# A change to a kernel

A Trainium2 kernel in raw Bass. Each change is traced through the code before it is run; then its result is given, and at the end why.

## The inputs

From the reference program:

~~~python
D_MODEL = 1024
BATCH = 1
SEQ = 512
DEPTH = 1
D_RWKV = D_MODEL
RWKV_HEAD = 64
RWKV_HEADS = D_RWKV // RWKV_HEAD
LORA_W = 64
LORA_A = 64
LORA_G = 128
DECAY_SCALE = math.exp(-0.5)
GN_EPS = 64e-5
D_CONV = D_MODEL
CONV_WIDTH = 31
N_EXPERTS = 64
TOP_K = 8
N_GROUPS = 8
TOPK_GROUPS = 4
D_EXPERT = 256
D_SHARED = 256
ROUTED_SCALE = 2.5
MOE_BLOCK = 1024
N_BRANCH = 2
LN_EPS = 1e-5
RW_SPLITS = (D_RWKV, D_RWKV, D_RWKV, LORA_W, LORA_W, LORA_A, LORA_A, LORA_G)
RW_COLS = sum(RW_SPLITS)
P_TOTAL = RW_COLS + 2 * D_CONV + N_BRANCH * D_MODEL
kernel_name = "hybrid_rwkv7_conformer_moe_encoder"
_drawn_inputs = setup_inputs
def setup_inputs(seed: int = 0) -> dict:
    key = jax.random.key(seed)
    ks = iter(jax.random.split(key, 48))
    L, D, E, F, Fs = DEPTH, D_MODEL, N_EXPERTS, D_EXPERT, D_SHARED
    beta = (8.0 * DEPTH) ** -0.25
    nrm = lambda shape, s: jax.random.normal(next(ks), shape, jnp.float32) * s
    uni = lambda shape, lo, hi: jax.random.uniform(next(ks), shape, jnp.float32, lo, hi)
    gain = lambda shape: 1.0 + nrm(shape, 0.05)
    return {
        "x": nrm((BATCH, SEQ, D), 1.0),
        "c": nrm((BATCH, D), 1.0),
        "ada_w": nrm((L, D, 6 * D), 0.5 * D ** -0.5),
        "ada_b": nrm((L, 6 * D), 0.02),
        "w_in": nrm((L, D, P_TOTAL), D ** -0.5),
        "shift_mu": uni((L, 2, RW_COLS), 0.0, 0.5),
        "w0": uni((L, 2, D_RWKV), -5.0, 1.0),
        "w_up": nrm((L, 2, LORA_W, D_RWKV), 0.1),
        "a0": nrm((L, 2, D_RWKV), 0.2),
        "a_up": nrm((L, 2, LORA_A, D_RWKV), 0.5 * LORA_A ** -0.5),
        "g_up": nrm((L, LORA_G, D_RWKV), LORA_G ** -0.5),
        "k_k": 0.85 + nrm((L, D_RWKV), 0.05),
        "k_a": gain((L, D_RWKV)),
        "r_k": nrm((L, RWKV_HEADS, RWKV_HEAD), 0.1),
        "lnx_w": gain((L, D_RWKV)),
        "lnx_b": nrm((L, D_RWKV), 0.02),
        "conv_w": nrm((L, CONV_WIDTH, D_CONV), CONV_WIDTH ** -0.5),
        "conv_b": nrm((L, D_CONV), 0.02),
        "cnorm_w": gain((L, D_CONV)),
        "cnorm_b": nrm((L, D_CONV), 0.02),
        "cpw_w": nrm((L, D_CONV, D), beta * D_CONV ** -0.5),
        "cpw_b": nrm((L, D), 0.02),
        "gate_b": nrm((L, N_BRANCH, D), 0.1),
        "w_o": nrm((L, D, D), beta * D ** -0.5),
        "ln1_w": gain((L, D)),
        "ln1_b": nrm((L, D), 0.02),
        "router_w": nrm((L, D, E), D ** -0.5),
        "router_b": nrm((L, E), 0.01),
        "exp_gate": nrm((L, E, D, F), D ** -0.5),
        "exp_up": nrm((L, E, D, F), D ** -0.5),
        "exp_down": nrm((L, E, F, D), beta * F ** -0.5),
        "sh_gate": nrm((L, D, Fs), D ** -0.5),
        "sh_up": nrm((L, D, Fs), D ** -0.5),
        "sh_down": nrm((L, Fs, D), beta * Fs ** -0.5),
        "ln2_w": gain((L, D)),
        "ln2_b": nrm((L, D), 0.02),
    }
def setup_inputs(seed=0):
    import zlib
    import numpy as np
    out = dict(_drawn_inputs(seed))
    spreads = {}
    factors = {'lnx_b': 2.804, 'conv_b': 2.867, 'cnorm_b': 3.016, 'ln2_b': 2.943, 'cnorm_w': 2.823}
    for name, (base, spread) in spreads.items():
        noise = np.random.default_rng([zlib.crc32(name.encode()), seed]).standard_normal(out[name].shape)
        drawn = base * np.exp(spread * noise) if base else spread * noise
        out[name] = __import__('jax').numpy.asarray(drawn.astype(out[name].dtype))
    for name, factor in factors.items():
        out[name] = (out[name] * factor).astype(out[name].dtype)
    return out
~~~

## The kernel

This version passes the check below. Parts that the changes do not touch are left out, as marked.

~~~python
from contextlib import ExitStack
import math
import concourse.bass as bass
from concourse import mybir
F32 = mybir.dt.float32
I32 = mybir.dt.int32
F32R = mybir.dt.float32r
ALU = mybir.AluOpType
ACT = mybir.ActivationFunctionType
AX_X = mybir.AxisListType.X
P = 128
T = 512
D = 1024
# ... lines 14 to 22 left out
def hold(pool, sem, value, held):
    pool.wait_ge(sem, value)
    pool.sem_inc(held, 1)
# ... lines 26 to 36 left out
    def wait(self, but=0):
# ... lines 38 to 65 left out
    def keep(ap, base, pattern, mult, op=ALU.is_ge):
# ... lines 67 to 108 left out
def modulation_and_norm(nc, g, x, c, ada_w, ada_b, shift_mu, conv_w, conv_b, cnorm_w, cnorm_b, cpw_b, gate_b,
                        w0, a0, k_k, k_a, r_k, lnx_w, lnx_b, w_in):
    with ExitStack() as ctx:
# ... lines 112 to 240 left out
        def _(v):
# ... lines 242 to 246 left out
            v.sem_inc(rows_read, 1)
# ... lines 248 to 257 left out
            v.sem_inc(rows_read, 1)
# ... lines 259 to 320 left out
def tap_plan():
    work = {"ha": 0.7, "r": 1.7, "k": 1.7, "v": 1.7, "lora": 1.7}
    quota, ends, credit, done = [], [], 0.0, 0
    for n in range(N_U):
        credit += 5.45 + (4.0 if n in MOD_AFTER else 0.0) - 1.3 - (work.get(TILES[n - 1][0], 0.0) if n else 2.5)
        there = 2 * CW * (n // 4)
        q = max(0, min(int(credit / 0.67), there - done, KC * CW - done))
        credit = min(credit - 0.67 * q, 4.0)
        quota.append(q)
        done += q
        while len(ends) < KC // 2 and done >= 2 * CW * (len(ends) + 1):
            ends.append(n)
    assert done == KC * CW
    return quota, ends
def projections_and_conv(nc, g, ada_w, ada_b, w_in, cpw_w, w_up, a_up):
    with ExitStack() as ctx:
# ... lines 337 to 368 left out
        names = """w_high w_low tile_done base_done padded taps conv_done mean_done cent sq_done var_done std_done
            lora_in inb_in wst_in lo_tanh kk_done kk_sq ss_done root_done kk_floor kk_rn zw th logw scanned edone
            exps gauss pchain achain keyed rs_done nrm silu h_high h_split mod_done part_done part_read u_split mrow_done mod_out brow_in""".split()
        S = {n: s.sem(n) for n in names}
# ... lines 373 to 436 left out
        def _(pool):
# ... lines 438 to 440 left out
            def decay_and_rate(d):
                pool.wait_ge(S["th"], 2 * d + 2)
                ch(nc.gpsimd.tensor_scalar(tw[d], tw[d], -DS / 2, -DS / 2, ALU.mult, ALU.add))
                pool.sem_inc(S["logw"], 1)
# ... lines 445 to 451 left out
                nc.gpsimd.tensor_tensor(tw[d], Ls[d], tw[d], ALU.subtract).then_inc(S["edone"], 1)
# ... lines 453 to 544 left out
        def _(act):
# ... lines 546 to 601 left out
            def exps(d):
                act.wait_ge(S["edone"], d + 1)
# ... lines 604 to 643 left out
        def _(v):
# ... lines 645 to 696 left out
            def scan(d):
                v.wait_ge(S["logw"], d + 1)
                r = slice(None) if d == 0 else slice(None, None, -1)
                nc.vector.tensor_tensor_scan(Ls[d][:, r], g["cmask"][:], tw[d][:, r], 0.0, ALU.mult, ALU.add).then_inc(S["scanned"], 1)
# ... lines 701 to 711 left out
            for n in range(N + 1):
# ... lines 713 to 730 left out
                    normal()
                if n == E_CONV + 6:
                    v.wait_ge(S["root_done"], 1)
                    ch(nc.vector.tensor_scalar(nrm, nrm, 1e-12, None, ALU.max))
                    nc.vector.reciprocal(nrm, nrm).then_inc(S["kk_rn"], 1)
                if n == E_CONV + 11:
                    scan(0)
                if n == E_CONV + 13:
                    scan(1)
def constants(nc, g):
    with ExitStack() as ctx:
        s = Scope(nc, ctx, "const")
        ms, done = s.sem("ms"), s.sem("done")
        block = ctx.enter_context(nc.Block())
        @block.gpsimd
        def _(pool):
            nc.gpsimd.memset(g["ident"][:], 0.0).then_inc(ms, 1)
            nc.gpsimd.memset(g["cz"][:], 0.0).then_inc(done, 1)
            nc.gpsimd.memset(g["sel"][:, 0:7], 0.0).then_inc(done, 1)
            nc.gpsimd.memset(g["sel"][:, 7:8], 1.0).then_inc(done, 1)
            nc.gpsimd.memset(g["sel"][:, 8:15], 0.0).then_inc(done, 1)
            nc.gpsimd.memset(g["mean1024"][:], 1.0 / D).then_inc(done, 1)
            nc.gpsimd.memset(g["eps"][:, 0:1], LN_EPS).then_inc(done, 1)
            nc.gpsimd.memset(g["eps"][:, 1:2], 64e-5).then_inc(done, 1)
            pool.wait_ge(ms, 1)
            nc.gpsimd.affine_select(out=g["ident"][:], in_=g["ident"][:], compare_op=ALU.not_equal, fill=1.0, base=0,
                                    pattern=[[-1, P]], channel_multiplier=1).then_inc(done, 1)
NCH = T // C
PAIRS = D // P
JOBS = 2 * PAIRS
DS = math.exp(-0.5)
GN_EPS = 64e-5
HALF_C = C // 2
QUAD = NCH // 2
UNITS = 2
QS = 4
RAS = 3
BL = 16
NB = C // BL
HEADS = [slice(h * HD, (h + 1) * HD) for h in range(2)]
CORNER = BL * C + BL
PLANE = 2 * NB * CORNER
IMAGE = NCH * PLANE
FILL = {0: {"A": (("TQ", 0),), "B": (("Z", 1), ("TV", 0), ("Z", 2)), "C": (("Z", 3), ("MV", 0), ("GB", 2)), "D": (("Z", 4), ("TB", 0)),
            "E": (("Z", 5), ("TK", 0), ("GB", 3), ("ZW", 4)), "F": (("Z", 6), ("GK", 1), ("Z", 7)), "G": (("SS", 2),), "H": (("G", 0),),
            "I": ()},
        1: {"A": (("TQ", 0),), "B": (("Z", 1), ("MEAN", -1), ("Z", 2)), "C": (("Z", 3), ("MV", 0), ("KN", 2)), "D": (("Z", 4), ("TB", 0)),
# ... lines 778 to 784 stand in the diff
            n, k, end = J - 1, k, JOBS
        elif name in BY_PAIR:
            n, k, end = J // 2 + k, 0, PAIRS
        else:
            n, k, end = J + k, 0, JOBS
        if 0 <= n < end:
            yield name, n, k
def order(d):
    return list(range(NCH)) if d == 0 else list(range(NCH - 1, -1, -1))
class UnitUses:
    def __init__(self):
        self.use, self.of, self.taken = {}, {}, 0
        self.take(FIRST)
        for J in range(JOBS):
            for at in "ABCDE":
                self.take(fills(J, at))
            self.take([("AC", J, 0)])
            self.take(fills(J, "F"))
            self.take([("PR", J, 0)])
            for at in "GHI":
                self.take(fills(J, at))
        self.take([("MEAN", PAIRS - 1, 0), ("VAR", PAIRS - 1, 0), ("DV", PAIRS - 1, 0)])
    def take(self, keys):
        for key in keys:
            if key[0] != "Z":
                self.use[key] = (self.taken % UNITS, self.taken // UNITS)
                self.of[self.use[key]] = key
                self.taken += 1
def rwkv(nc, g, w_up, a_up, g_up):
    plan = UnitUses()
    uses = plan.use
    with ExitStack() as ctx:
        s = Scope(nc, ctx, "rwkv")
        inb = [g["inb0"]] + [s.sb(f"inb{i}", [P, 3, T]) for i in range(1, 3)]
        lo = g["lo"]
        wst = [g["wst0"], s.sb("wst1", [P, 2, P])]
        gst = s.sb("gst", [P, P])
        par, lnx = g["par"], g["lnx"]
        kk = [g["kk0"], s.sb("kk1", [P, T])]
        sq, sq2 = g["sq"], s.sb("sq2", [P, T])
        nrm, rn, dev, rd = (s.sb(n, [P, QUAD, 2]) for n in ("nrm", "rn", "dev", "rd"))
        tw, ta, lw, Ls, Es = (s.sb(n, [P, T]) for n in ("tw", "ta", "lw", "Ls", "Es"))
        eE, eN, eL = (s.sb(n, [P, T]) for n in ("eE", "eN", "eL"))
        kd = g["kd"]
        bb = s.sb("bb", [P, T])
        bon = [s.sb(f"bon{i}", [P, T]) for i in range(3)]
        gbuf = [s.sb(f"gbuf{i}", [P, T]) for i in range(2)]
# ... lines 832 to 845 left out
        W, AC, RP = (s.sb(n, [P, NCH, 2, C]) for n in ("W", "AC", "RP"))
        Sb = s.sb("Sb", [P, 2, C])
        yf, fsq, yn = (s.sb(n, [P, T]) for n in ("yf", "fsq", "yn"))
        fin = [s.sb(f"fin{i}", [P, 2, T]) for i in range(2)]
        mlow, mup, mg, side, eye, sum64, mean64, cmask = (g[n] for n in MASKS)
        unit = [s.ps(f"unit{i}", (P, 2, 512)) for i in range(UNITS)]
        sbank, ybank, tbank, xbank = (s.ps(n) for n in ("sbank", "ybank", "tbank", "xbank"))
        X = xbank[:, 0:BL * BL].rearrange("p (i j) -> p i j", i=BL)
        full = [s.sem(f"full{i}") for i in range(UNITS)]
        free = [s.sem(f"free{i}") for i in range(UNITS)]
        names = """gst_ready kk_sq th logw scanned edone kk_done exps
            bd_ready masks unit_mat zeroed cleared ra_read rat_ready dumped0 dumped1 blocks solved stored landed0 landed1 start_ready u_full u_read t_full tn_ready tt_ready t5a t5d ac_dve
            s_full s_ready ys_done y_full y_read rkk bon_done gm_done cent squared rn_ready rd_ready merged
            vchain pchain achain""".split()
        S = {n: s.sem(n) for n in names}
        in_ready = [s.sem(f"in_ready{i}") for i in range(3)]
        wst_ready, fin_ready = ([s.sem(f"{n}{i}") for i in range(2)] for n in ("wst_ready", "fin_ready"))
        block = ctx.enter_context(nc.Block())
        def rep(ap, n):
            a = ap.unsqueeze(1)
            return a.broadcast_to([P, n] + list(ap.shape[1:]))
        def flat(ap):
            return ap.rearrange("p a t -> p (a t)")
        def wait_full(eng, key):
            u, n = uses[key]
            eng.wait_ge(full[u], n + 1)
            return unit[u]
        def wait_read(eng, key):
            u, n = uses[key]
            eng.wait_ge(free[u], n + 1)
        def now_read(ins, key):
            ins.then_inc(free[uses[key][0]], 1)
        def rows_of(image, d, c):
            return bass.AP(image.tensor, d * IMAGE + c * NB * CORNER, [[C, HD], [PLANE, NCH], [1, C]])
        def corners_of(image, first, n):
            return bass.AP(image.tensor, first * CORNER, [[CORNER, n], [C, BL], [1, BL]])
        def per_head(ap):
            return ap.rearrange("p (h c) -> p h c", h=2)[:, :, 0]
        @block.sync
        def _(sp):
            sp.sem_inc(in_ready[0], 48)
            sp.sem_inc(wst_ready[0], 64)
            def load_inputs(p):
                if p >= 3:
                    wait_full(sp, ("TV", 2 * (p - 3), 0))
                    sp.wait_ge(S["bon_done"], p - 2)
# ... lines 892 to 899 stand in the diff
            def load_gate(p):
                if p >= 1:
                    wait_read(sp, ("G", p - 1, 0))
                sp.dma_start(gst[:], g_up[0, :, p * P:(p + 1) * P]).then_inc(S["gst_ready"], 16)
            def load_fin(p):
                if p >= 2:
                    sp.wait_ge(S["merged"], p - 1)
                sp.dma_start(fin[p % 2][:, 0], g["gate"][0, p]).then_inc(fin_ready[p % 2], 16)
                sp.dma_start(fin[p % 2][:, 1], g["yb"][p]).then_inc(fin_ready[p % 2], 16)
            def from_gram(s, d):
                if d == 0:
                    sp.wait_ge(S["ra_read"], 2 * s + 1)
                    src = RAs[(2 * s) % RAS]
                else:
                    sp.wait_ge(S["rat_ready"], s + 1)
                    src = RAT
                if s >= 1:
                    sp.wait_ge(S["blocks"], 32 * s)
                for c in range(2):
                    sp.dma_start(rows_of(g["gram"], d, c), src[HEADS[c]]).then_inc(S[f"dumped{d}"], 16)
            def blocks_of(s, d):
                sp.wait_ge(S[f"dumped{d}"], 32 * (s + 1))
                if s >= 1:
                    sp.wait_ge(S["solved"], s)
                sp.dma_start(XR[HEADS[d]], corners_of(g["gram"], d * HD, HD)).then_inc(S["blocks"], 16)
            def to_images(s):
                if s == 0:
                    sp.wait_ge(S["cleared"], 64)
                else:
                    sp.wait_ge(S["landed0"], 32 * s)
                    sp.wait_ge(S["landed1"], 32 * s)
                sp.wait_ge(S["solved"], s + 1)
                sp.dma_start(corners_of(g["solved"], 0, P), XS[:]).then_inc(S["stored"], 16)
                sp.wait_ge(S["stored"], 16 * (s + 1))
                if s >= 1:
                    wait_full(sp, ("AC", 2 * (s - 1), 0))
                for c in range(2):
                    sp.dma_start(land[0][HEADS[c]], rows_of(g["solved"], 0, c)).then_inc(S["landed0"], 16)
                if s >= 1:
                    sp.wait_ge(S["u_full"], 4 * s - 1)
# ... lines 940 to 947 stand in the diff
            sp.wait_ge(S["zeroed"], 4)
            for d in range(2):
                for c in range(2):
                    sp.dma_start(rows_of(g["solved"], d, c), Us[0][0][HEADS[c]]).then_inc(S["cleared"], 16)
            load_gate(0)
            load_fin(0)
            load_fin(1)
            to_images(0)
            for p in range(PAIRS - 1):
                if p + 2 < PAIRS:
                    load_inputs(p + 2)
                for d in range(2):
                    from_gram(p + 1, d)
                    blocks_of(p + 1, d)
                if p >= 2:
                    load_fin(p)
                load_gate(p + 1)
                to_images(p + 1)
            load_fin(PAIRS - 1)
        @block.gpsimd
        def _(pool):
            ch = Chain(pool, S["pchain"])
            def v3(ap):
                return ap.rearrange("p (n c) -> p n c", c=C)
            def decay_and_rate(q):
                p, d = divmod(q, 2)
                pool.wait_ge(S["th"], q + 1)
                nc.gpsimd.tensor_scalar(lw[:], tw[:], -DS / 2, -DS / 2, ALU.mult, ALU.add).then_inc(S["logw"], 1)
                ch.mark(nc.gpsimd.tensor_scalar(kd[:, d], ta[:], par[:, p, 5:6], par[:, p, 6:7], ALU.mult, ALU.add))
                ch(nc.gpsimd.tensor_scalar(bb[:], ta[:], 0.5, 0.5, ALU.mult, ALU.add))
                ch(nc.gpsimd.tensor_tensor(kd[:, d], kd[:, d], inb[p % 3][:, 1], ALU.mult))
                pool.wait_ge(S["scanned"], q + 1)
                pool.wait_ge(S["logw"], q + 1)
                nc.gpsimd.tensor_tensor(Es[:], Ls[:], lw[:], ALU.subtract).then_inc(S["edone"], 1)
            def bonus_terms(p):
                if p >= 1:
                    wait_read(pool, ("BO", p - 1, 0))
                ch(nc.gpsimd.tensor_tensor(sq[:], inb[p % 3][:, 0], kd[:, 0], ALU.mult))
                nc.gpsimd.tensor_scalar(sq[:], sq[:], par[:, p, 7:8], None, ALU.mult).then_inc(S["rkk"], 1)
            def keys(q):
                p, d = divmod(q, 2)
                kp, Qq, Kq = kk[p % 2], QR[q % QS], KB[q % QS]
                if d == 0:
                    wait_read(pool, ("KN", p, 0))
                ch(nc.gpsimd.tensor_tensor(bb[:], bb[:], kp[:], ALU.mult))
                if q >= QS:
                    wait_read(pool, ("PR", q - QS, 0))
                pool.wait_ge(S["exps"], q + 1)
                ch.mark(nc.gpsimd.tensor_tensor(Qq[:, 0], v3(kp[:]), v3(eE[:]), ALU.mult))
                ch.mark(nc.gpsimd.tensor_tensor(Kq[:, 1], v3(bb[:]), v3(eN[:]), ALU.mult))
                ch.mark(nc.gpsimd.tensor_tensor(Qq[:, 1], v3(inb[p % 3][:, 0]), v3((eL if d == 0 else eE)[:]), ALU.mult))
                ch(nc.gpsimd.tensor_tensor(Kq[:, 0], v3(kd[:, d]), v3(eN[:]), ALU.mult))
                pool.sem_inc(S["bd_ready"], 1)
            def bonus(p):
                wait_read(pool, ("BO", p, 0))
                ch(nc.gpsimd.tensor_tensor(bon[p % 3][:], bon[p % 3][:], inb[p % 3][:, 2], ALU.mult))
                nc.gpsimd.tensor_scalar(bon[p % 3][:], bon[p % 3][:], lnx[:, 1, p:p + 1], None, ALU.add).then_inc(S["bon_done"], 1)
            def gates(p):
                wait_read(pool, ("G", p, 0))
                pool.wait_ge(fin_ready[p % 2], 32 * (p // 2 + 1))
                nc.gpsimd.tensor_tensor(gbuf[p % 2][:], gbuf[p % 2][:], fin[p % 2][:, 0], ALU.mult).then_inc(S["gm_done"], 1)
            def level_masks():
                for d, (low, high) in enumerate(((mlow, mup), (mup, mlow))):
                    ch.mark(nc.gpsimd.memset(mj[d][:, 1], 0.0))
                    for b in range(2):
                        ch.mark(nc.gpsimd.tensor_scalar(mj[d][:, 0, b], low[:, 4], side[:, b:b + 1], -1.0, ALU.mult, ALU.mult))
                    ch.wait()
                    ch(nc.gpsimd.memset(mj[d][:, 1, d], -1.0))
# ... lines 1016 to 1032 stand in the diff
                if J + 3 < JOBS:
                    decay_and_rate(J + 3)
                if J + 3 < JOBS:
                    keys(J + 3)
                if d == 1:
                    gates(p)
                else:
                    if p + 1 < PAIRS:
                        bonus_terms(p + 1)
                    bonus(p)
        @block.tensor
        def _(pe):
            def begin(key):
                u, n = uses[key]
                if n > 0:
                    pe.wait_ge(free[u], n)
                    name, k, _ = plan.of[u, n - 1]
                    if name == "AC":
                        pe.wait_ge(S["ac_dve"], k + 1)
                return unit[u]
            def end(ins, key):
                ins.then_inc(full[uses[key][0]], 1)
            def mm(out, lhsT, rhs, start=True, stop=True):
                return nc.tensor.matmul(out, lhsT, rhs, start=start, stop=stop)
            def add(out, lhsT, rhs, start):
                return nc.tensor.matmul(out, lhsT, rhs, start=start, stop=True, skip_group_check=True)
            def crossed():
                return [(i, h, c) for i in range(QUAD) for h in range(2) for c in range(2)]
            def low_rank(key):
                q = key[1]
                p, d = divmod(q, 2)
                pe.wait_ge(wst_ready[p % 2], 64 * (p // 2 + 1))
                o = begin(key)
                for h in range(2):
                    ts = slice(h * T // 2, (h + 1) * T // 2)
                    for w in range(2):
                        hs = HEADS[d if w == 0 else 1 - d]
                        ins = mm(o[:, w, ts], wst[p % 2][hs, w], lo[hs, w, ts])
                end(ins, key)
            def norm_kk(key):
                pe.wait_ge(S["kk_sq"], key[1] + 1)
                o = begin(key)
                for b in range(QUAD):
                    ins = mm(o[:, 0, 2 * b:2 * b + 2], sq2[:, b * P:(b + 1) * P], per_head(sum64[:]))
                end(ins, key)
            def mean(key):
                pe.wait_ge(S["y_read"], key[1] + 1)
# ... lines 1080 to 1086 left out
            def spread(key):
                name, p, _ = key
                pe.wait_ge(S["rn_ready" if name == "KN" else "rd_ready"], p if name == "KN" else p + 1)
                o, src = begin(key), rn if name == "KN" else rd
# ... lines 1091 to 1094 left out
            def bonus(key):
                pe.wait_ge(S["rkk"], key[1] + 1)
# ... lines 1097 to 1100 left out
            def gram(key):
                name, q, _ = key
                of = 1 if name == "GB" else 0
                pe.wait_ge(S["bd_ready"], q + 1)
# ... lines 1105 to 1109 left out
            def turn(key):
                name, J, _ = key
                p = J // 2
                if name == "TV":
                    pe.wait_ge(in_ready[p % 3], 48 * (p // 3 + 1))
# ... lines 1115 to 1121 left out
            def values(key):
                _, J, _ = key
                wait_read(pe, ("TV", J - J % 2, 0))
                wait_read(pe, ("GK", J, 0))
# ... lines 1126 to 1160 left out
            def read_out(J):
# ... lines 1162 to 1165 left out
                wait_read(pe, ("GB", J, 0))
# ... lines 1167 to 1205 left out
            def product(key):
                {"TV": turn, "TQ": turn, "TK": turn, "TB": turn, "MV": values, "GB": gram, "GK": gram, "ZW": low_rank, "SS": norm_kk, "BO": bonus,
                 "G": gate, "MEAN": mean, "VAR": variance, "DV": spread, "KN": spread}[key[0]](key)
# ... lines 1209 to 1214 left out
            for key in FIRST:
# ... lines 1216 to 1247 left out
        def _(act):
# ... lines 1249 to 1251 left out
            def squares(p):
                act.wait_ge(in_ready[p % 3], 48 * (p // 3 + 1))
                act.wait_ge(S["bd_ready"], 2 * (p - 1))
                nc.scalar.activation(kk[p % 2][:], inb[p % 3][:, 1], ACT.Copy, scale=par[:, p, 4:5]).then_inc(S["kk_done"], 1)
                nc.scalar.activation(sq2[:], inb[p % 3][:, 1], ACT.Square, scale=par[:, p, 4:5]).then_inc(S["kk_sq"], 1)
            def tanh_parts(key):
                q = key[1]
                p, d = divmod(q, 2)
                act.wait_ge(S["edone"], q)
# ... lines 1261 to 1265 left out
                act.sem_inc(S["th"], 1)
            def exps(q):
                act.wait_ge(S["edone"], q + 1)
# ... lines 1269 to 1274 left out
                act.sem_inc(S["exps"], 1)
            def gram_half(key):
                q = key[1]
                o = wait_full(act, key)[:].rearrange("p h (i a t) -> p h i a t", i=QUAD, a=2)
                nc.scalar.activation(RAs[q % RAS][:].rearrange("p (h i) t -> p h i t", h=2), o[:, :, :, 0], ACT.Copy).then_inc(S["ra_read"], 1)
            def last_level(J):
                act.wait_ge(S["t_full"], 2 * J + 2)
                d = J % 2
                rows, cs = slice(d * HALF_C, (d + 1) * HALF_C), slice((1 - d) * HALF_C, (2 - d) * HALF_C)
                nc.scalar.activation(Tts[d][rows, :, cs], tbank[rows].rearrange("p (n t) -> p n t", n=NCH)[:, :, cs], ACT.Copy).then_inc(S["t5a"], 1)
# ... lines 1285 to 1289 left out
                nc.scalar.activation(Sb[:, (n + 1) % 2], sbank[:, c * C:(c + 1) * C], ACT.Copy,
                                     scale=GC[:, J % 8, c:c + 1]).then_inc(S["s_ready"], 1)
            def square_centred(p):
                act.wait_ge(S["cent"], p + 1)
                nc.scalar.activation(fsq[:], yf[:], ACT.Square).then_inc(S["squared"], 1)
            def root(key):
                o = wait_full(act, key)
                src = o[:, 0, 0:2 * QUAD].rearrange("p (b h) -> p b h", h=2)
                now_read(nc.scalar.activation(nrm[:], src, ACT.Sqrt) if key[0] == "SS" else
                         nc.scalar.activation(dev[:], src, ACT.Sqrt, bias=g["eps"][:, 1:2]), key)
            def fill(J, at):
                for key in fills(J, at):
                    name, n, k = key
                    if name == "Z" and k < NCH - 1:
                        next_state(n, k)
                    elif name != "Z":
                        read(key)
            def read(key):
                name, n, _ = key
                if name in ("SS", "VAR"):
                    root(key)
                elif name == "GB":
                    gram_half(key)
                elif name in ("KN", "DV", "GK", "MEAN"):
                    pass
                elif name == "TQ":
                    copied(key, W[:, :, 0].rearrange("p (h i) t -> p h i t", h=2), by_head(wait_full(act, key)))
                elif name == "MV":
                    copied(key, W[:, :, 1], wait_full(act, key)[:, 0].rearrange("p (n t) -> p n t", n=NCH), scale=-1.0)
                elif name == "TB":
                    copied(key, RBs[n % QS][:, :, 1].rearrange("p (h i) t -> p h i t", h=2), by_head(wait_full(act, key)))
                elif name in ("TV", "TK"):
                    copied(key, (Vtm if name == "TV" else Kt)[:].rearrange("p (h i) t -> p h i t", h=2), by_head(wait_full(act, key)))
                elif name == "ZW":
                    tanh_parts(key)
                elif name == "BO":
                    if n >= 3:
                        act.wait_ge(S["merged"], n - 2)
                    copied(key, bon[n % 3][:], wait_full(act, key)[:, 0])
                elif name == "G":
                    if n >= 2:
                        act.wait_ge(S["merged"], n - 1)
                    copied(key, gbuf[n % 2][:], wait_full(act, key)[:, 0])
            for done in ("th", "exps"):
                act.sem_inc(S[done], 2)
            for done in ("kk_done", "kk_sq"):
# ... lines 1336 to 1344 stand in the diff
            for J in range(JOBS):
                p, d = divmod(J, 2)
                fill(J, "A")
                if J + 3 < JOBS:
                    exps(J + 3)
                fill(J, "B")
                if d == 1 and p >= 1:
                    square_centred(p - 1)
                fill(J, "C")
                fill(J, "D")
                last_level(J)
                if d == 0 and p + 2 < PAIRS:
                    squares(p + 2)
                fill(J, "E")
                o = wait_full(act, ("AC", J, 0))
                copied(("AC", J, 0), AC[:, QUAD:NCH].rearrange("p u a t -> p (u a t)"), o[:, 1])
                fill(J, "F")
                fill(J, "G")
                fill(J, "H")
                next_state(J, 0)
                fill(J, "I")
            for n in range(1, NCH - 1):
                next_state(JOBS - 1, n)
            square_centred(PAIRS - 1)
            root(("VAR", PAIRS - 1, 0))
        @block.vector
        def _(v):
            ch = Chain(v, S["vchain"])
            v.sem_inc(S["scanned"], 2)
            def norm_inverse(p):
                wait_read(v, ("SS", p, 0))
                ch(nc.vector.tensor_scalar(nrm[:], nrm[:], 1e-12, None, ALU.max))
                nc.vector.reciprocal(rn[:], nrm[:]).then_inc(S["rn_ready"], 1)
            def inverse_deviation(p):
                wait_read(v, ("VAR", p, 0))
                nc.vector.reciprocal(rd[:], dev[:]).then_inc(S["rd_ready"], 1)
            def normed_keys(p):
                o = wait_full(v, ("KN", p, 0))
                v.wait_ge(S["kk_done"], p + 1)
                now_read(nc.vector.tensor_tensor(kk[p % 2][:], kk[p % 2][:], o[:, 0], ALU.mult), ("KN", p, 0))
            def scan(q):
                v.wait_ge(S["logw"], q + 1)
                v.wait_ge(S["exps"], q)
                r = slice(None) if q % 2 == 0 else slice(None, None, -1)
                nc.vector.tensor_tensor_scan(Ls[:, r], cmask[:], lw[:, r], 0.0, ALU.mult, ALU.add).then_inc(S["scanned"], 1)
            def gram_read(key):
                name, q, _ = key
                d = q % 2
                if name == "GB":
                    v.wait_ge(S["ra_read"], q + 1)
# ... lines 1395 to 1402 left out
            def turn_gram(q):
                nc.vector.transpose(RAT[:].rearrange("p n t -> p (n t)"), RAs[q % RAS][:].rearrange("p n t -> p (n t)")).then_inc(S["rat_ready"], 1)
# ... lines 1405 to 1419 left out
            def solve(ks):
                for k in ks:
                    shape = [P, k, BL - k]
                    part = tmp[:, 0:k, 0:BL - k]
                    ch(nc.vector.tensor_tensor(part, XR[:, 0:k, k:k + 1].broadcast_to(shape), X[:, k:k + 1, k:BL].broadcast_to(shape), ALU.mult))
                    ch(nc.vector.tensor_tensor(X[:, 0:k, k:BL], X[:, 0:k, k:BL], part, ALU.subtract))
                    if k == 1:
                        nc.vector.tensor_copy(XS[:], X).then_inc(S["solved"], 1)
            def output(p):
                v.wait_ge(S["y_full"], 2 * p + 2)
                nc.vector.tensor_copy(yf[:], ybank[:]).then_inc(S["y_read"], 1)
            def centre(key):
                o = wait_full(v, key)
                now_read(nc.vector.tensor_tensor(yf[:], yf[:], o[:, 0], ALU.subtract), key)
                wait_read(v, key)
                v.sem_inc(S["cent"], 1)
            def merge(p, part):
                if part == 0:
                    o = wait_full(v, ("DV", p, 0))
                    now_read(nc.vector.tensor_tensor(yn[:], yf[:], o[:, 0], ALU.mult), ("DV", p, 0))
                    wait_read(v, ("DV", p, 0))
                elif part == 1:
                    v.wait_ge(S["bon_done"], p + 1)
                    ch(nc.vector.scalar_tensor_tensor(yn[:], yn[:], lnx[:, 0, p:p + 1], bon[p % 3][:], ALU.mult, ALU.add))
                elif part == 2:
                    v.wait_ge(S["gm_done"], p + 1)
                    ch(nc.vector.tensor_tensor(yn[:], yn[:], gbuf[p % 2][:], ALU.mult))
                else:
                    v.wait_ge(fin_ready[p % 2], 32 * (p // 2 + 1))
                    nc.vector.tensor_tensor(g["u1T"][:, p], yn[:], fin[p % 2][:, 1], ALU.add).then_inc(S["merged"], 1)
            def below(J, level):
                v.wait_ge(S["u_full"], 2 * J + level + 1)
                d = J % 2
                if level == 0:
                    half = slice(d * BL, (d + 1) * BL)
                    nc.vector.tensor_tensor(Us[d][0][:].rearrange("p n (b t) -> p n b t", b=2)[:, :, :, half], tbank[:].rearrange("p (n b t) -> p n b t", n=NCH, b=2)[:, :, :, half],
                                            narrow(d, half), ALU.mult).then_inc(S["u_read"], 1)
                else:
                    cs = slice(d * HALF_C, (d + 1) * HALF_C)
                    nc.vector.tensor_scalar(Us[d][1][:, :, cs], tbank[:].rearrange("p (n t) -> p n t", n=NCH)[:, :, cs],
                                            mj[d][:, 1, d, 0:1], None, ALU.mult).then_inc(S["u_read"], 1)
            def in_pairs(ap):
                return ap.rearrange("p n (b t) -> p (n b) t", b=2)
            def narrow(d, half):
                return rep(mj[d][:, 0, :, half], NCH)
            def raise_level(J):
                Tt = Tts[J % 2]
                v.wait_ge(S["t_full"], 2 * J + 1)
                half = slice((1 - J % 2) * BL, (2 - J % 2) * BL)
                part = in_pairs(Tt[:])[:, :, half]
                nc.vector.tensor_tensor(part, part, in_pairs(tbank[:].rearrange("p (n t) -> p n t", n=NCH))[:, :, half], ALU.add).then_inc(S["tt_ready"], 1)
                v.wait_ge(S["tt_ready"], J + 1)
                turned(Tn, Tt).then_inc(S["tn_ready"], 1)
            def last_level(J):
                v.wait_ge(S["t_full"], 2 * J + 2)
                d = J % 2
# ... lines 1476 to 1493 stand in the diff
                p, d = divmod(J, 2)
                merging = d == 0 and p >= 2
                solving = d == 1 and p + 1 < PAIRS
                if solving:
                    solve_first(p + 1)
                    solve(range(15, 9, -1))
                below(J, 0)
                if d == 0:
                    start(J + 1)
                else:
                    if p >= 1:
                        centre(("MEAN", p - 1, 0))
                raise_level(J)
                if d == 1 and p + 2 < PAIRS:
                    normed_keys(p + 2)
                if solving:
                    solve((9, 8))
                below(J, 1)
                if d == 0 and J + 2 < JOBS:
                    gram_read(("GB", J + 2, 0))
                if merging:
                    merge(p - 2, 1)
                    merge(p - 2, 2)
                if solving:
                    solve((7, 6))
                last_level(J)
                if merging:
                    merge(p - 2, 3)
                if solving:
                    solve(range(5, 0, -1))
                if d == 0 and J + 3 < JOBS:
                    gram_read(("GB", J + 3, 0))
                    turn_gram(J + 3)
                o = wait_full(v, ("AC", J, 0))
                nc.vector.tensor_copy(AC[:, 0:QUAD].rearrange("p u a t -> p (u a t)"), o[:, 0]).then_inc(S["ac_dve"], 1)
                if J + 1 < JOBS:
                    gram_read(("GK", J + 1, 0))
                if d == 0 and p >= 1:
                    output(p - 1)
                o = wait_full(v, ("PR", J, 0))[:].rearrange("p b (i a t) -> p b i a t", i=QUAD, a=2)
                nc.vector.tensor_tensor(RP[:, :, 0].rearrange("p (i b) t -> p b i t", b=2),
                                        QR[J % QS][:, 1].rearrange("p (i b) t -> p b i t", b=2), o[:, :, :, 0], ALU.subtract)
                now_read(nc.vector.tensor_tensor(RP[:, :, 1].rearrange("p (i b) t -> p b i t", b=2),
                                                 rep(rep(eye[:], QUAD), 2), o[:, :, :, 1], ALU.subtract), ("PR", J, 0))
                if d == 1 and p >= 1:
                    inverse_deviation(p - 1)
                if J + 4 < JOBS:
                    scan(J + 4)
                if d == 0 and p + 2 < PAIRS:
                    norm_inverse(p + 2)
# ... lines 1544 to 1573 left out
def mix_and_route(nc, g, x, w_o, ln1_w, ln1_b, router_w, router_b, sh_gate, sh_up, sh_down):
    with ExitStack() as ctx:
        s = Scope(nc, ctx, "mix")
        wo = s.sb("wo", [P, KC, D])
        rows = s.sb("rows", [P, 5, D])
# ... lines 1579 to 1601 left out
        before = s.sb("before", [P, P])
# ... lines 1603 to 1623 left out
        def _(sp):
# ... lines 1625 to 1628 left out
            for n, vec in enumerate((mod[2 * D:3 * D], ln1_w[0], ln1_b[0], mod[4 * D:5 * D], mod[3 * D:4 * D])):
                sp.dma_start(rows[:, n], row_of(vec)).then_inc(rows_in, 16)
# ... lines 1631 to 1642 left out
        def _(pool):
# ... lines 1644 to 1667 left out
            for t in range(TT):
                pool.wait_ge(u2_normed, t + 1)
                nc.gpsimd.tensor_tensor(xs[:, t], u2n[:, t % 2], rows[:, 3], ALU.mult).then_inc(scaled, 1)
                pool.wait_ge(scaled, t + 1)
                nc.gpsimd.tensor_tensor(xs[:, t], xs[:, t], rows[:, 4], ALU.add).then_inc(u2_ready, 1)
# ... lines 1673 to 1738 left out
        def _(v):
            ch = Chain(v, dve)
            v.wait_ge(rows_in, 80)
            ch.mark(nc.vector.tensor_scalar(rows[:, 0], rows[:, 0], 1.0, None, ALU.add))
            ch(nc.vector.tensor_scalar(rows[:, 3], rows[:, 3], 1.0, None, ALU.add))
# ... lines 1744 to 1752 left out
            for t in range(TT):
                v.wait_ge(mixed, t + 1)
                for h in range(2):
                    hs_ = slice(h * 512, (h + 1) * 512)
                    nc.vector.tensor_tensor(tmp[:, hs_], bank[2 * t + h][:], rows[:, 0, hs_], ALU.mult).then_inc(mix_read, 1)
# ... lines 1758 to 1760 left out
                ch(nc.vector.tensor_tensor(tmp[:], tmp[:], rows[:, 1], ALU.mult))
                ch(nc.vector.tensor_tensor(g["x1"][:, t], tmp[:], rows[:, 2], ALU.add))
# ... lines 1763 to 1772 left out
            for t in range(TT):
# ... lines 1774 to 1788 left out
                v.sem_inc(a_ready, 1)
# ... lines 1790 to 1805 left out
            v.sem_inc(nb_ready, 1)
# ... lines 1807 to 1823 left out
            v.sem_inc(m_ready, 1)
# ... lines 1825 to 1830 left out
def moe(nc, g, exp_gate, exp_up, exp_down, ln2_w, ln2_b):
    with ExitStack() as ctx:
# ... lines 1833 to 1839 left out
        S_ = s.sb("S", [P, TT, P], BF16)
# ... lines 1841 to 1873 left out
        def _(sp):
# ... lines 1875 to 1887 left out
            def ups(b):
                for k in range(2):
                    e = expert(sp, b + 1 + k)
                    sp.wait_ge(w_split, 4 * (b + k))
                    load_up(b + 1 + k, 1 - k, e)
# ... lines 1893 to 1897 left out
            with sp.Fori(0, TRIPS) as i:
                with sp.If(2 * i + 1 < m):
                    ups(2 * i + 2)
# ... lines 1901 to 1948 left out
        def _(pe):
# ... lines 1950 to 1985 left out
            for sem in (hm_done, y0_read, y1_read):
                pe.sem_inc(sem, 1)
# ... lines 1988 to 2056 left out
        def _(v):
# ... lines 2058 to 2069 left out
            def rows(b, q):
                v.wait_ge(i_done, b + 1)
                ch(nc.vector.tensor_reduce(val[:, bass.ds(b, 1)].rearrange("p a c -> p (a c)"), pI[:, 0:GRP * GCOLS].rearrange("p (a c) -> p a c", a=GRP), AX_X, ALU.add))
                nc.vector.tensor_scalar(idx[q][:], val[:, bass.ds(b, 1), 0], float(NO_ROW), None, ALU.add).then_inc(i_ready, 1)
# ... lines 2074 to 2093 left out
            for b in range(2):
                match(b, b)
                rows(b, b)
# ... lines 2097 to 2099 left out
            rows(2, 0)
            def first():
# ... lines 2102 to 2105 left out
                rows(3, 1)
            def body(b, p, i):
# ... lines 2108 to 2112 left out
                rows(b + 3, 1 - p)
# ... lines 2114 to 2125 left out
def last_norm(nc, g, out):
    with ExitStack() as ctx:
        s = Scope(nc, ctx, "last")
        rows = g["last_rows"]
# ... lines 2130 to 2175 left out
        def _(v):
            ch = Chain(v, dve)
            for t in range(TT):
# ... lines 2179 to 2189 left out
                ch(nc.vector.tensor_tensor(acc[:, t], acc[:, t], rows[:, 0], ALU.mult))
# ... lines 2191 to 2201 left out
            ch(nc.vector.tensor_tensor(acc[:, t], acc[:, t], rows[:, 1], ALU.mult))
            nc.vector.tensor_tensor(acc[:, t], acc[:, t], rows[:, 2], ALU.add).then_inc(last_ready, 1)
        @block.gpsimd
        def _(pool):
            def shift_rows(t):
                pool.wait_ge(normed, t + 1)
                nc.gpsimd.tensor_tensor(acc[:, t], acc[:, t], rows[:, 1], ALU.mult).then_inc(scaled, 1)
                pool.wait_ge(scaled, t + 1)
                nc.gpsimd.tensor_tensor(acc[:, t], acc[:, t], rows[:, 2], ALU.add).then_inc(out_ready, 1)
# ... lines 2211 to 2290 left out
~~~

## The check

Each version is built for the chip and then run in the instruction-level simulator with its race detector on. The run must end, and the outputs must be finite and agree with the reference within bounds. A version can fail by a data race, a semaphore race, a deadlock, NaN or inf, wrong values, a read of memory that it has not written, or a refusal by the build. The simulator fills memory that was never written with NaN and refuses most reads of bytes that still belong to an earlier tile. The race detector takes semaphore waits and drains, with what follows from them, as order. Queue order serves between TensorE's matmuls and transposes, except in the row-tile case below; on another engine it does not order a compute instruction's write after an earlier compute instruction's read, whatever the distance. It also counts as data races, when nothing orders them, two engines on one PSUM bank and 32-partition quadrant, reads included; two matmuls from different row tiles of one tiling mode into one bank and quadrant; and two Pool instructions in which different Q7 cores both read or both write the same 16 partitions, the cores being counted from each operand's start partition. A wait on an engine's compute instruction covers its earlier compute instructions. Most reads of SBUF or PSUM bytes last written under another tensor's name are refused, padding included.

## Change 1, to the kernel above

~~~diff
--- before.py
+++ after.py
@@ -778,7 +778,7 @@
             "E": (("Z", 5), ("TK", 0), ("ZW", 4)), "F": (("Z", 6), ("VAR", -1), ("GK", 1), ("Z", 7)), "G": (("BO", 1),), "H": (),
             "I": (("DV", -1),)}}
 BY_PAIR = ("MEAN", "VAR", "DV", "SS", "KN", "BO", "G")
-FIRST = (("GB", 0, 0), ("GB", 1, 0), ("GK", 0, 0), ("SS", 1, 0), ("ZW", 2, 0), ("KN", 1, 0), ("BO", 0, 0), ("ZW", 3, 0))
+FIRST = (("GB", 0, 0), ("GB", 1, 0), ("GK", 0, 0), ("ZW", 2, 0), ("SS", 1, 0), ("KN", 1, 0), ("BO", 0, 0), ("ZW", 3, 0))
 def fills(J, at):
     for name, k in FILL[J % 2][at]:
         if name == "Z":
@@ -892,8 +892,12 @@
                     sp.wait_ge(S["bd_ready"], 2 * (p - 2))
                 if p >= 2:
                     sp.wait_ge(S["th"], 2 * (p - 1))
+                rows(p)
+                ups(p)
+            def rows(p):
                 for j in range(3):
                     sp.dma_start(inb[p % 3][:, j], g["rkv"][j, p]).then_inc(in_ready[p % 3], 16)
+            def ups(p):
                 for d in range(2):
                     for w, up in enumerate((w_up, a_up)):
                         sp.dma_start(wst[p % 2][HEADS[d if w == 0 else 1 - d], w], up[0, d, :, p * P:(p + 1) * P]).then_inc(wst_ready[p % 2], 16)
@@ -940,8 +944,9 @@
                     sp.wait_ge(S["start_ready"], 2 * s)
                 for c in range(2):
                     sp.dma_start(land[1][HEADS[c]], rows_of(g["solved"], 1, c)).then_inc(S["landed1"], 16)
+            ups(1)
             from_gram(0, 0)
-            load_inputs(1)
+            rows(1)
             from_gram(0, 1)
             blocks_of(0, 0)
             blocks_of(0, 1)
@@ -1016,17 +1021,17 @@
                     ch.mark(nc.gpsimd.tensor_scalar(mj[d][:, 1, d], mj[d][:, 1, d], side[:, 1 - d:2 - d], None, ALU.mult))
                 ch.wait()
                 pool.sem_inc(S["masks"], 1)
+            for done in ("bd_ready", "logw", "edone"):
+                pool.sem_inc(S[done], 2)
+            pool.sem_inc(S["rkk"], 1)
             for d in range(2):
                 for level in range(2):
                     nc.gpsimd.memset(Us[d][level][:], 0.0).then_inc(S["zeroed"], 1)
-            for done in ("logw", "edone", "bd_ready"):
-                pool.sem_inc(S[done], 2)
-            pool.sem_inc(S["rkk"], 1)
             ch(nc.gpsimd.memset(I16[:], 0.0))
             nc.gpsimd.affine_select(out=I16[:], in_=I16[:], compare_op=ALU.not_equal, fill=1.0, base=0,
                                     pattern=[[1, BL], [-1, BL]], channel_multiplier=0).then_inc(S["unit_mat"], 1)
+            level_masks()
             decay_and_rate(2)
-            level_masks()
             keys(2)
             for J in range(JOBS):
                 p, d = divmod(J, 2)
@@ -1336,9 +1341,9 @@
                 act.sem_inc(S[done], 1)
             read(("GB", 0, 0))
             read(("GB", 1, 0))
+            read(("ZW", 2, 0))
             squares(1)
             read(("SS", 1, 0))
-            read(("ZW", 2, 0))
             read(("BO", 0, 0))
             exps(2)
             read(("ZW", 3, 0))
@@ -1476,18 +1481,20 @@
                 rows, cs = slice(HD + d * HALF_C, HD + (d + 1) * HALF_C), slice((1 - d) * HALF_C, (2 - d) * HALF_C)
                 nc.vector.tensor_copy(Tts[d][rows, :, cs], tbank[rows].rearrange("p (n t) -> p n t", n=NCH)[:, :, cs]).then_inc(S["t5d"], 1)
             gram_read(("GB", 0, 0))
+            v.wait_ge(S["ra_read"], 2)
+            turn_gram(1)
             gram_read(("GB", 1, 0))
-            turn_gram(1)
             gram_read(("GK", 0, 0))
-            norm_inverse(1)
+            scan(2)
             v.wait_ge(S["unit_mat"], 1)
             solve_first(0)
-            solve(range(15, 9, -1))
+            solve(range(15, 12, -1))
+            norm_inverse(1)
+            solve(range(12, 8, -1))
             normed_keys(1)
-            scan(2)
-            solve(range(9, 0, -1))
+            solve(range(8, 0, -1))
+            scan(3)
             start(0)
-            scan(3)
             v.wait_ge(S["masks"], 1)
             v.wait_ge(S["zeroed"], 4)
             for J in range(JOBS):
~~~

### Trace

1. The diff in order.
 - `FIRST`: `("ZW", 2, 0)` moves ahead of `("SS", 1, 0)`; this touches the `unit0`/`unit1` assignment and `full`/`free`.
 - SP `load_inputs`: the body is split into `rows(p)` (`inb`, `in_ready`) and `ups(p)` (`wst`, `wst_ready`).
 - SP prologue: `ups(1)` comes before `from_gram(0, 0)`, and `rows(1)` replaces `load_inputs(1)` after it.
 - Pool: the initial increments of `bd_ready`, `logw`, `edone` and `rkk` come before the `Us` memsets; `level_masks()` comes before `decay_and_rate(2)`.
 - ACT: `read(("ZW", 2, 0))` comes before `squares(1)`.
 - DVE: `turn_gram(1)` and `scan(2)` move earlier, `norm_inverse(1)` goes into the solve, the solve ranges are recut, and `scan(3)` comes before `start(0)`.

2. Unit slots. Old: GB0 (0,0), GB1 (1,0), GK0 (0,1), SS1 (1,1), ZW2 (0,2), KN1 (1,2), BO0 (0,3), ZW3 (1,3). New: ZW2 (1,1), SS1 (0,2), the rest unchanged. Eight keys are still taken, so every later use keeps its slot. `uses` drives `begin`, `wait_full` and `now_read` alike.

3. Can PE, ACT and DVE lock in the new order? PE ZW2 needs `wst_ready[1]` >= 64 and `free[1]` >= 1, released by the GB1 read. SS1 needs `kk_sq` >= 2 and `free[0]` >= 2, the latter from GK0 on DVE. KN1 needs `rn_ready` >= 1 and `free[1]` >= 2, from ZW2 on ACT. BO0 needs `free[0]` >= 3 (SS1), and ZW3 needs `free[1]` >= 3 (KN1 in `normed_keys(1)`). ACT reads ZW2, SS1, BO0, ZW3 in PE order. DVE reads GB0, GB1, GK0, KN1. No cycle appears here.

4. Does the early `scan(2)` block? It needs `logw` >= 3 and `exps` >= 2. ACT adds 2 to `exps` up front. Pool adds 2 to `logw`, and the third comes from `decay_and_rate(2)` after `th` >= 3. That comes from ZW2, which needs the GB0/GB1/GK0 sequence already issued on DVE, not any later DVE work. It closes. Pool's `scanned` wait of 3 is met by this scan.

5. Does `scan(3)` before `start(0)` block? It needs `logw` >= 4 and `exps` >= 3. `exps(2)` on ACT follows BO0 and `edone` >= 3. Pool finishes `keys(2)` after `free[1]` >= 3 for KN1, given by the earlier `normed_keys(1)`. Then trip J=0 starts with `decay_and_rate(3)`, which needs `th` >= 4 from ZW3. ZW3 is the last FIRST product and does not need `start(0)`. `Ls` is overwritten after `exps` >= 3, as in the old order.

6. `turn_gram(1)` reads `RAs[1]` and writes `RAT`. The added `v.wait_ge(S["ra_read"], 2)` covers ACT's second `gram_half`. It closes. `norm_inverse(1)` touches `nrm` and `rn` only, while the solve uses `X`, `XR` and `tmp`. The ranges 15..13, 12..9, 8..1 still cover 15..1 once each.

7. Weights: `ups(1)` fills `wst[1]`, four DMAs, 64 on `wst_ready[1]`, before PE's `wait_ge(wst_ready[1], 64)`. The buffer is the new `wst1`, so nothing older reads it. Later calls go through `load_inputs`, which still runs both helpers after its waits.

8. Inputs: `rows(1)` writes `inb[1]` by three DMAs, 48 on `in_ready[1]`. Readers of `inb[1]` at the start: ACT `squares(1)` with `act.wait_ge(in_ready[1], 48)`, PE TV for J=2 with its own wait, and Pool. No `in_ready` wait stands in that function.

9. What ordered that read before? Pool waits `th` >= 3. The initial count is 2, so the third is ACT's `act.sem_inc(S["th"], 1)` in `tanh_parts` for ZW2. In the old ACT order `squares(1)` stood first, with its wait on `in_ready[1]` >= 48, so `th` = 3 carried the landed rows along.

10. Is that still so? ACT now runs GB0, GB1, then ZW2 with `act.wait_ge(S["edone"], 2)` (met by Pool's initial 2) and the ZW2 product. Only afterwards does it meet `squares(1)` and the `in_ready[1]` wait. The PE chain behind ZW2 is `wst_ready[1]`, `free[1]`, and the earlier GB0, GB1, GK0. `wst_ready[1]` belongs to `ups(1)`, a different set of DMAs, issued even before `rows(1)`. The Trainium skill's DMA page states that only a DMA's full completion count says its data has landed, and that queues do not order DMAs.

11. Could another wait in Pool's path close it? Before the `inb` read Pool passes only the memsets, `I16`, `level_masks()` and `th` >= 3; the chain waits concern Pool's own work. `scanned` and `logw` waits come after the read. `wait_read(pool, ("KN", 1, 0))` in `keys(2)` would carry `in_ready`, through SS1 and `squares(1)`, but it too comes later. The middle lines of `tanh_parts` (1261-1265) are left out; its visible part waits for `edone`, and nothing printed there names `in_ready`.

12. Other trips: for q = 4, `squares(2)` runs at J=0 before stage E of J=1 reads ZW4, so `th` = 5 still implies `in_ready[2]`. For q = 3, `th` = 4 follows `squares(1)` on ACT. Only q = 2 lost its edge.

13. Remaining Pool moves: the early `rkk` increment admits BO0, whose `g["sq"]` comes from the previous phase. The `zeroed` total is still 4, for SP and DVE. `level_masks()` writes `mj`, unrelated to the `tw`/`ta` values.

14. Weighing: no lock and no count mismatch appears. The DMA write of `inb[1][:, 1]` and Pool's read of the same bytes in `decay_and_rate(2)` have no semaphore path between them. In time the rows may well have landed, since `level_masks()` delays Pool, so stale or NaN data is less certain than the missing order. The forecast is that the race detector reports this pair as a data race.

Verdict before the run: it fails with a data race (chance of passing: 6 in 100).

### Result

The version failed with a data race.

~~~text
RaceCondition: Single-core race (core 0)
READ(rwkv_inb1) without proper synchronization with prior op WRITE(rwkv_inb1) that updates rwkv_in_ready1 to 32, but this READ only waited on rwkv_in_ready1 >= 0 since its last clear or decrement (8 increments before that are not counted). The prior op is SDMA packets on HWDGE queue of SP (qSPDynamicHW) engines 0,1,2,3,4,5,6,7,8,9,10,11,12,13,14,15 (#144 on engine 0).
Prior Instruction I-4034 :  SP DMACopy out=[dt.float32@rwkv_inb1_set+512:[[1536, 128], [1, 512]]] in=[dt.float32@scratch_rkv_set+589824:[[512, 128], [1, 512]]] queue=qSPDynamicHW mode=Copy oob_is_err=True cce_op=AluOpType.bypass single_packet=False ant_dge_precooked=True  update:S[rwkv_in_ready1]+=16
Current Instruction I-4374 :  PL TensorTensor wait:S[rwkv_pchain]>=13 out=[dt.float32@pre_set+6144:[[8192, 128], [1, 512]]] in=[dt.float32@pre_set+6144:[[8192, 128], [1, 512]], dt.float32@rwkv_inb1_set+512:[[1536, 128], [1, 512]]] op=AluOpType.mult  update:S[rwkv_pchain]++1
~~~

## Trying a fix

Steps 9 to 11 found this fault. I-4034 is the `j` = 1 copy of `rows(1)`, raising `rwkv_in_ready1` to 32; I-4374 is Pool's multiply in `decay_and_rate(2)`, ordered only by `rwkv_pchain` and `th`. It needs its own wait for all 48.

~~~diff
--- before.py
+++ after.py
@@ -981,4 +981,5 @@
                 ch.mark(nc.gpsimd.tensor_scalar(kd[:, d], ta[:], par[:, p, 5:6], par[:, p, 6:7], ALU.mult, ALU.add))
                 ch(nc.gpsimd.tensor_scalar(bb[:], ta[:], 0.5, 0.5, ALU.mult, ALU.add))
+                pool.wait_ge(in_ready[p % 3], 48 * (p // 3 + 1))
                 ch(nc.gpsimd.tensor_tensor(kd[:, d], kd[:, d], inb[p % 3][:, 1], ALU.mult))
                 pool.wait_ge(S["scanned"], q + 1)
~~~

Pool now waits for all three copies before it reads `inb[1]`, which also covers `bonus_terms(1)` and `keys(2)`. `rows(1)` needs only the first Gram read, so no cycle appears. The next load of each buffer waits for `bon_done`, raised after both Pool waits on the old count, so the counts do not race. The remaining risk is a second fault in the reordered prologue, behind left-out lines such as `start`. Chance of passing: 88 in 100.

The patched version passed the check.

The run confirms that the wait closes the race, and that the risk feared behind left-out lines such as `start` did not appear; the patched version was not run on a chip. The patch cures the fault: Pool can still issue the first three operations of `decay_and_rate(2)` before the rows land, and no part of the change is given up. For q above 2 the wait repeats what `th` already implies. The printed lines show no other place to mend.

## Why change 1 failed

The deciding rule comes from the Trainium skill's DMA page: only a DMA's full completion count shows that its data has landed. Before the change the old ACT order protected the read, since `squares(1)` and its DMA wait stood ahead of the `th` increment. The chip is exposed too, since nothing orders the read after the write. Whether stale bytes would actually be read there was not run.

The trace in hindsight. The forecast was right, and by the real cause. Steps 9 and 10 decided it.

Step 12 is false in "before stage E of J=1 reads ZW4". `("ZW", 4)` in stage E gives n = J + 4, so ZW4 is read at J = 0. `squares(2)` still stands before `fill(J, "E")` in that trip, so its conclusion, that only q = 2 lost the edge, holds.

Step 11 noted the unprinted lines of `tanh_parts`; the message settles that doubt. The patched version keeps the reordered slots and scans of steps 2 to 6, so the check found no deadlock in them. The trace named no second fault, and the run showed none.

To carry over. When a semaphore increment is moved ahead of another instruction block on its engine, list the waits in that block and check whether a consumer on another engine relied on the increment to carry them, above all a wait for a DMA's full count.
